# A change to a kernel

A Trainium2 kernel in raw Bass. Each change is traced through the code before it is run; then its result is given, and at the end why.

## The inputs

From the reference program:

~~~python
D_MODEL = 2048
BATCH = 1
SEQ = 128
DEPTH = 2
DEC_BATCH = 1
DEC_SEQ = 128
PAST_LEN = 128
GRID_W = 64
N_MIXERS = 2
N_HEADS = 16
HEAD_DIM = D_MODEL // N_HEADS
NA_ROWS_MAX = 8
NA_COLS = 16
RPB_R = 2 * NA_ROWS_MAX - 1
RPB_C = 2 * NA_COLS - 1
S5_CH = 16
S5_GROUPS = D_MODEL // S5_CH
S5_P = 64
Q_BLOCK = 128
EPS = 1e-6
DT_MIN = 0.001
DT_MAX = 0.1
kernel_name = "hybrid_na_s5_prefix_denoise_step"
_drawn_inputs = setup_inputs
def setup_inputs(seed: int = 0) -> dict:
    key = jax.random.key(seed)
    ks = jax.random.split(key, 32)
    f32 = jnp.float32
    d = D_MODEL
    sd = d ** -0.5
    def nrm(k, shape, s=1.0):
        return jax.random.normal(k, shape, f32) * s
    n_idx = jnp.arange(S5_P, dtype=f32)
    return {
        "x_prompt": nrm(ks[0], (BATCH, SEQ, d)),
        "x_sample": nrm(ks[1], (DEC_BATCH, DEC_SEQ, d)),
        "cache_l0_k": nrm(ks[2], (DEC_BATCH, PAST_LEN, N_HEADS, HEAD_DIM)),
        "cache_l0_v": nrm(ks[3], (DEC_BATCH, PAST_LEN, N_HEADS, HEAD_DIM)),
        "state_l1_s5": nrm(ks[4], (DEC_BATCH, 2, 2, S5_GROUPS, S5_P), 0.5),
        "c": nrm(ks[5], (DEC_BATCH, d)),
        "c_ctx": nrm(ks[6], (d,)),
        "l0_norm_g": 1.0 + nrm(ks[7], (d,), 0.1),
        "l0_w_ada": nrm(ks[8], (d, 3 * d), 0.5 * sd),
        "l0_b_ada": nrm(ks[9], (3 * d,), 0.01),
        "l0_w_in": nrm(ks[10], (d, 4 * d), sd),
        "l0_rpb": nrm(ks[11], (N_HEADS, RPB_R, RPB_C), 0.1),
        "l0_w_out": nrm(ks[12], (d, d), sd),
        "l1_norm_g": 1.0 + nrm(ks[13], (d,), 0.1),
        "l1_w_ada": nrm(ks[14], (d, 3 * d), 0.5 * sd),
        "l1_b_ada": nrm(ks[15], (3 * d,), 0.01),
        "l1_w_in": nrm(ks[16], (d, 2 * d), sd),
        "l1_a_re": -0.5 + nrm(ks[17], (2, S5_GROUPS, S5_P), 0.01),
        "l1_a_im": jnp.pi * n_idx + nrm(ks[18], (2, S5_GROUPS, S5_P), 0.01),
        "l1_log_dt": jax.random.uniform(ks[19], (2, S5_GROUPS), f32,
                                        minval=math.log(DT_MIN), maxval=math.log(DT_MAX)),
        "l1_b_re": nrm(ks[20], (2, S5_GROUPS, S5_P, S5_CH), (2.0 * S5_CH) ** -0.5),
        "l1_b_im": nrm(ks[21], (2, S5_GROUPS, S5_P, S5_CH), (2.0 * S5_CH) ** -0.5),
        "l1_c_re": nrm(ks[22], (2, S5_GROUPS, S5_CH, S5_P), (2.0 * S5_P) ** -0.5),
        "l1_c_im": nrm(ks[23], (2, S5_GROUPS, S5_CH, S5_P), (2.0 * S5_P) ** -0.5),
        "l1_d": nrm(ks[24], (d,)),
        "l1_w_glu": nrm(ks[25], (d, d), sd),
        "l1_b_glu": nrm(ks[26], (d,), 0.01),
        "l1_w_out": nrm(ks[27], (d, d), sd),
        "final_norm_g": 1.0 + nrm(ks[28], (d,), 0.1),
    }
def setup_inputs(seed=0):
    import zlib
    import numpy as np
    out = dict(_drawn_inputs(seed))
    spreads = {}
    factors = {'cache_l0_k': 2.937,
     'l0_b_ada': 4.257,
     'l0_rpb': 64.0,
     'l1_b_ada': 3.047,
     'l1_a_re': 20.615,
     'l1_b_glu': 64.0,
     'l1_c_re': 3.219,
     'l1_c_im': 3.234}
    for name, (base, spread) in spreads.items():
        noise = np.random.default_rng([zlib.crc32(name.encode()), seed]).standard_normal(out[name].shape)
        drawn = base * np.exp(spread * noise) if base else spread * noise
        out[name] = __import__('jax').numpy.asarray(drawn.astype(out[name].dtype))
    for name, factor in factors.items():
        out[name] = (out[name] * factor).astype(out[name].dtype)
    return out
~~~

## The kernel

This version passes the check below. Parts that the changes do not touch are left out, as marked.

~~~python
import math
from contextlib import ExitStack
import concourse.bass as bass
from concourse import mybir
import numpy as np
F32 = mybir.dt.float32
F32R = mybir.dt.float32r
ALU = mybir.AluOpType
ACT = mybir.ActivationFunctionType
AX = mybir.AxisListType.X
P = 128
D = 2048
KT = D // P
NS = 2
BN = 512
CK = 4
NCK = KT // CK
NH = 16
HB = BN // P
EPS = 1e-6
QSCALE = float(P) ** -0.5
GRID_W, NA_COLS, NA_ROWS = 64, 16, 8
NEG = -1e30
S5G, S5P, S5C = 128, 64, 16
CH = 4
NCH = P // CH
M2 = NS * NCH
NW = 4
NR = 16
GW = 2 * NR
NDL = 2 * CH - 1
NQ = 4 * NW
GQ = 2 * NR // 4
B_IN0, B_OUT0, B_IN1, B_GLU, B_OUT1, B_END = 0, 16, 20, 28, 32, 36
A_EARLY = 8
UB = 2 * NCK
NU = B_END * UB
AHEAD = 3
TG = KT // 2
STAGES = (B_IN0, B_OUT0, B_IN1, B_GLU, B_OUT1)
def table_units(n):
    if n < 3:
        return ((3, 9, 6, 11, 12), (11, 14, 14, 19, 20), (17, 21, 20, 27, 28))[n]
    if n < 12:
        steps = ((1, 5, 4, 8, 9), (10, 14, 13, 17, 18), (17, 21, 20, 27, 28))[n % 3]
        return tuple(UB * 4 * (n // 3) + u for u in steps)
    steps = ((2, 6, 5, 9, 10), (8, 12, 11, 15, 16), (16, 20, 19, 22, 23), (22, 26, 25, 28, 29))[n - 12]
    return tuple(UB * B_OUT0 + u for u in steps)
ROUND = 1.5 * 2.0 ** 23
TWO_PI_HI = 6.28125
TWO_PI_LO = 2 * math.pi - TWO_PI_HI
def ada_beside(b):
    if 2 <= b < 14:
        return 8 + b - 2
    if B_OUT0 <= b < B_OUT0 + 4:
        return 20 + b - B_OUT0
    return None
B_PAIR = B_GLU
ORDER_AT = tuple(UB * (B_IN1 + 1 + w) + 4 for w in range(NW))
U_AT = tuple(x + 2 for x in ORDER_AT)
TICK, TICKS2, PER_UNIT = 1.11, 1.85, 2.8
def scan_plan():
    sums, starts, ends, ticks = [U_AT[0] + 2, U_AT[1] + 2, None, None], [None] * NW, [None] * NW, {}
    done, room = [0] * NW, 0.0
    for k in range(sums[0], UB * B_END):
        room = min(room + PER_UNIT, 2 * PER_UNIT)
        while True:
            due = [w for w in range(NW) if sums[w] is not None and k >= sums[w] + 4 and done[w] < NCH]
            cost = TICKS2 if len(due) == 2 else TICK
            if not due or room < cost:
                break
            room -= cost
            ticks.setdefault(k, []).append([(w, done[w]) for w in due])
            for w in due:
                starts[w] = k if done[w] == 0 else starts[w]
                done[w] += 1
                if done[w] == NCH:
                    ends[w] = k + 1
                    if w + 2 < NW:
                        sums[w + 2] = k + 2
        room = 0.0 if not due else room
    return tuple(sums), tuple(ends), ticks
S_AT, HY_AT, SCAN = scan_plan()
Y_AT = tuple(x + (4 if w < 2 else 3) for w, x in enumerate(HY_AT))
X_AT = {226: 3, 230: 4, 231: 5, 234: 6, 235: 7}
YZ_AT = (230, 231, 235, 236)
BT_FROM = 84
def place(k):
    for first in (B_IN0, B_PAIR):
        j = k - UB * first
        if 0 <= j < 2 * UB:
            return first + j // 2 % 2, 2 * (j // 4) + j % 2
    return k // UB, k % UB
def w_slot(g):
    if g < 6:
        return g % 2, g // 2 + 1
    return (g % 4, g // 4 + 2) if g % 4 < 2 else (g % 4, 8 + (g - 6) // 4 + 1)
def c_slot(n):
    return (n % 2, n // 2 + 1) if n < 8 else (n % 4, n // 4 + (3 if n % 4 < 2 else -1))
def s5_at(starts, n, k):
    return next(((w, k - x) for w, x in enumerate(starts) if 0 <= k - x < n), None)
def quarters_at(starts, k):
    return [(w, q) for w, x in enumerate(starts) for q in range(4) if x + (q // 2 if w == NW - 1 else q) == k]
def ahead(k):
    b, u = k // UB, k % UB
    if k < 2 * UB:
        return ()
    if b in (B_PAIR, B_PAIR + 1):
        return (X_AT[k],) if k in X_AT else ()
    return (u + AHEAD,) if b in STAGES and u + AHEAD < TG else ()
def q_at(hb):
    return (1, 3) if hb else (2, 1)
def k_at(hb):
    return (2, 3) if hb else (2, 2)
def stage(k):
    return max(i for i, b in enumerate(STAGES) if UB * b <= k)
def is_gate(a):
    return a % 12 >= 8
def fins(b):
    return sum(1 + is_gate(ada_beside(x)) for x in range(b) if ada_beside(x) is not None)
def fin_bank(b):
    return 4 if b == B_IN1 else 7
def ada_order(b):
    return sum(ada_beside(x) is not None for x in range(b))
def build(nc, d):
    with ExitStack() as ctx:
        K = 1024
        def at(name, shape, off, dt=F32):
            return nc.alloc_sbuf_tensor_at(name, shape, dt, offset=16512 + off)
        def sem(name):
            return ctx.enter_context(nc.semaphore(name))
# ... lines 132 to 137 left out
        X = at("X", [P, NS, D], 112 * K)
        gate = at("gate", [P, NS, D], 128 * K)
        WA = at("WA", [P, NS, D], 144 * K)
# ... lines 141 to 185 left out
        sb = at("sb", [P, 2, NCH, 2, 2 * GW], 112 * K)
        ub = [at(f"ub{i}", [P, NS, BN], (148 + 8 * i) * K) for i in range(2)]
        utf = at("utf", [P, NW, NR, M2], ar)
        hy = [at(f"hy{i}", [P, 2, 8, NCH, NS], x) for i, x in enumerate((ar + 16 * K, ar + 20 * K, ar + 24 * K, m + 8 * K))]
        u2p = at("u2p", [P, 8, 2 * CH * S5C], ar + 24 * K)
        h0 = at("h0", [P, NW, 2, 2 * GW], ar + 28 * K)
        fs = at("fs", [P, 2, S5G], ar + 30 * K)
        fso = at("fso", [P, 2, P], ar + 24 * K)
        u2 = at("u2", [P, CH, 2, P], m + 8 * K)
        ys = at("ys", [P, CH, NR * S5C], m + 12 * K)
        Y = at("Y", [P, NS, D], 48 * K)
        bglu = at("bglu", [P, D], ar)
        gfin = at("gfin", [P, D], ar + 8 * K)
        tg = at("tg", [P, 4, BN], ar + 16 * K)
        ps = ctx.enter_context(nc.psum_tensor("ps", [P, 8, BN], F32))
        band_d = nc.dram_tensor("band_scratch", (NW, 4, 4, 2, S5C, NDL * S5C), F32).ap()
        bt_d = nc.dram_tensor("btab_scratch", (NW, P, NR * 2 * P), F32).ap()
        ct_d = nc.dram_tensor("ctab_scratch", (NW, P, 4, 2 * CH * GQ * S5C), F32).ap()
        u_d = nc.dram_tensor("u_scratch", (NS * P, D), F32).ap()
        x_keep = nc.dram_tensor("x_keep", (P, NS * D), F32).ap()
        gate_keep = nc.dram_tensor("gate_keep", (P, NS * D), F32).ap()
        y_d = nc.dram_tensor("y_scratch", (NS * P, D), F32).ap()
        s_const, s_pole, s_x = sem("const_in"), sem("poles_in"), sem("x_in")
        s_parb, s_parc = sem("b_params_in"), sem("c_params_in")
        s_raw = [sem(f"raw_in{i}") for i in range(4)]
        s_araw = [sem(f"araw_in{i}") for i in range(2)]
        s_hi, s_lo, s_wused = sem("w_hi"), sem("w_lo"), sem("w_used")
        s_ada0, s_ada1 = sem("ada_early_used"), sem("ada_used")
        s_cz, s_cond, s_adasb = sem("cond_zero"), sem("cond_ready"), sem("ada_sb")
        s_adaE, s_adaEout = sem("ada_early_fin"), sem("ada_early_out")
        s_adafin, s_adaout, s_bg = sem("ada_fin"), sem("ada_out"), sem("bgate_in")
        s_evA, s_evV = sem("acc_evacuated_act"), sem("acc_evacuated_dve")
        s_tp, s_taff, s_xhi, s_xlo = sem("t_pe"), sem("t_affine"), sem("x_hi"), sem("x_lo")
        s_dve, s_pool = sem("dve_order"), sem("pool_order")
        s_ang, s_exp, s_pow = sem("s5_angles"), sem("s5_exp"), sem("s5_powers")
        s_pwb, s_pwc = sem("b_powers"), sem("c_powers")
        s_btm, s_btT, s_bs = sem("b_table"), sem("b_tr"), sem("b_staged")
        s_bsout = [sem(f"b_stored{i}") for i in range(2)]
        s_ctm, s_ends, s_bbm = sem("c_table"), sem("c_ends"), sem("bb_ready")
        s_ctout, s_dm, s_f = sem("c_stored"), sem("skip_in"), sem("s5_factors")
        s_band, s_bandsb, s_bandd, s_bandout = sem("band_pe"), sem("band_sb"), sem("band_d"), sem("band_stored")
        s_attin, s_kvout = sem("att_in"), sem("kv_out")
        s_qT, s_qTsb, s_kT, s_kTsb = sem("qT_pe"), sem("qT_sb"), sem("kT_pe"), sem("kT_sb")
        s_sc, s_sub, s_prob = sem("scores"), sem("scores_shifted"), sem("probs")
        s_pT, s_pTsb, s_pv, s_og = sem("pT_pe"), sem("pT_sb"), sem("pv"), sem("gated_o")
        s_x2in, s_stat, s_rstd = sem("x_again"), sem("square_sums"), sem("rstd")
        s_xn, s_xnv, s_xg, s_finA = sem("x_normed"), sem("x_normed_dve"), sem("x_times_g"), sem("final_act")
        s_ubout = [sem(f"u_stored{i}") for i in range(2)]
        s_u2, s_u2p = sem("u2_in"), sem("u2_ordered")
        s_uT, s_uTsb = sem("uT_pe"), sem("uT_sb")
        s_bt = [sem(f"btab_in{i}") for i in range(4)]
        s_kept, s_back = sem("x_gate_kept"), sem("x_gate_back")
        s_hyf, s_factors = sem("hy_forward"), sem("scan_factors")
        s_ct = [sem(f"ctab_in{i}") for i in range(4)]
        s_kd, s_h0, s_tact = sem("kd_in"), sem("h0_in"), sem("t_affine_act")
        s_S, s_Ssb = sem("S_pe"), sem("S_sb")
        s_scan, s_hy, s_y, s_ysb = sem("scan"), sem("hy"), sem("y_pe"), sem("y_sb")
        s_yout, s_yin = sem("y_stored"), [sem(f"y_in{i}") for i in range(NW)]
        s_yz = sem("y_times_z")
        s_fsT, s_fso = sem("fin_T"), sem("fin_sb")
# ... lines 246 to 249 left out
        def wait_evacuated(eng, b):
            if b < B_OUT0:
                eng.wait_ge(s_evA, NS * (b + 1))
            elif b < B_IN1:
                eng.wait_ge(s_evV, NS * (b - B_OUT0 + 1))
            elif b < B_GLU:
                eng.wait_ge(s_evA, NS * (B_OUT0 + b - B_IN1 + 1))
            else:
                eng.wait_ge(s_evV, NS * (B_IN1 - B_OUT0 + b - B_GLU + 1))
        def early_bank(c, half):
            return ((4, 0), (1, 3))[c][half] if c < 2 else 4
        def x_bank(n):
            return 5 + (n % 2 if n < TG else n % 3)
        def early_slot(e):
            i = e % 4
            return (raw[:, 2 + i], s_raw[2 + i]) if i < 2 else (araw[:, i - 2], s_araw[i - 2])
        def chain(eng, s):
            n = [0]
            def mark(ins):
                n[0] += 1
                ins.then_inc(s, 1)
                eng.wait_ge(s, n[0])
            return mark
        @block.sync
        def _(sp):
            for name, dst in (("condT", condT), ("ident", ident), ("selbc", selbc),
                              ("sel2", sel2), ("bT", bT), ("gT", gT)):
                sp.dma_start(dst[:], d[name]).then_inc(s_const, 16)
            def b_table_quarter(n):
                if n == 0:
                    for half in range(2):
                        sp.wait_ge(s_bsout[half], 16 * NQ)
                    sp.wait_ge(s_ctout, 16 * NQ)
                    sp.wait_ge(s_bandout, 128 * NW)
                if n >= 4:
                    sp.wait_ge(s_S, n - 3)
                sp.dma_start(btab[:, n % 4].rearrange("p r i c -> p (r i c)"),
                             bt_d[n // 4, :, n % 4 * 4 * 2 * P:(n % 4 + 1) * 4 * 2 * P]).then_inc(s_bt[n % 4], 16)
            for g in range(B_END * NCK):
                b, u = place(2 * g)
                c = u // 2
                for n in range(NQ):
                    if g == (BT_FROM if n < 4 else (S_AT[n // 4 - 1] + n % 4 + 8) // 2):
                        b_table_quarter(n)
                for e in {0: range(0, 16), 2: range(16, 24), 4: range(24, 32)}.get(g, ()):
                    if e >= 4:
                        sp.wait_ge(s_ada0, e - 3)
                    dst, landed = early_slot(e)
                    sp.dma_start(dst, d["wada"][e // 8 + 4 * (e // 4 % 2), :, e % 4]).then_inc(landed, 16)
                if 2 <= g < 6:
                    sp.wait_ge(s_wused, 2 * (g - 1))
                elif 6 <= g < 8:
                    sp.wait_ge(s_ada0, A_EARLY * NCK - 3 + g - 6)
                elif g >= 8:
                    sp.wait_ge(s_wused, 2 * (g - 3))
                slot = w_slot(g)[0]
                sp.dma_start(raw[:, slot], d["w"][b, :, c]).then_inc(s_raw[slot], 16)
                if g == 7:
                    for c in range(2):
                        sp.wait_ge(s_ada0, A_EARLY * NCK - 1 + c)
                        sp.dma_start(araw[:, c], d["wada"][ada_beside(2), :, c]).then_inc(s_araw[c], 16)
                b, half = (g // NCK - 1, 1) if g % NCK == 1 else (g // NCK, 0)
                if g % 2 == 1 and (b, half) > (2, 0) and ada_beside(b) is not None:
                    for c in (2 * half, 2 * half + 1):
                        n = NCK * ada_order(b) + c
                        if n >= 2:
                            sp.wait_ge(s_ada1, n - 1)
                        sp.dma_start(araw[:, n % 2], d["wada"][ada_beside(b), :, c]).then_inc(s_araw[n % 2], 16)
            for c in range(NCK):
                sp.wait_ge(s_finA, c + 1)
                sp.wait_ge(s_fin, c + 1)
                cols = slice(c * BN, (c + 1) * BN)
                sp.dma_start(d["y"][:, :, cols].rearrange("s p c -> p s c"), X[:, :, cols]).then_inc(s_out, 16)
            sp.wait_ge(s_out, 64)
        @block.gpsimd
        def _(pool):
# ... lines 326 to 334 left out
            def b_inputs(n):
                a = apw[:, :, :, n * GQ:(n + 1) * GQ]
                pool.dma_start(par[:, 0:2], d["par"][n, :, 0:2]).then_inc(s_parb, 16)
                pool.wait_ge(s_pow, 1)
                seq(nc.gpsimd.tensor_copy(pw[fwd, 0], a[fwd][:, :, ::-1][:, :, 1:CH + 1]))
                nc.gpsimd.tensor_copy(pw[bwd, 0], a[bwd][:, :, 0:CH]).then_inc(s_pwb, 1)
                pool.wait_ge(s_pwb, n + 1)
            def c_inputs(n):
                a = apw[:, :, :, n * GQ:(n + 1) * GQ]
                pool.dma_start(par[:, 2:4], d["par"][n, :, 2:4]).then_inc(s_parc, 16)
                seq(nc.gpsimd.tensor_copy(pw[fwd, 1], a[fwd][:, :, 1:CH + 1]))
                nc.gpsimd.tensor_copy(pw[bwd, 1], a[bwd][:, :, ::-1][:, :, 0:CH]).then_inc(s_pwc, 1)
                pool.wait_ge(s_pwc, n + 1)
# ... lines 348 to 374 left out
            def store_bands(w):
                pool.wait_ge(s_bandd, 4 * (w + 1))
                for j in range(4):
                    for e in range(2):
                        p0 = 32 * j + 16 * e
                        pool.dma_start(band_d[w, :, j, e].rearrange("q c k -> c q k"),
                                       bands[p0:p0 + 16, :, e].rearrange("p q k c -> p q (k c)")).then_inc(s_bandout, 16)
            def gate_bias(i):
                pool.dma_start(bgate[:], d["bgate"][i].partition_broadcast(P)).then_inc(s_bg, 16)
            def attention_inputs(hb):
                for name, dst in (("bias", bias_b), ("kcT", kc_b), ("vc", vc_b)):
                    pool.dma_start(dst[:], d[name][hb]).then_inc(s_attin, 16)
# ... lines 387 to 389 left out
            for hb in range(NH // HB):
# ... lines 391 to 393 left out
                if hb == 2:
                    pool.wait_ge(s_adaout, 8)
                    gate_bias(4)
                quarter(3 * hb)
# ... lines 398 to 400 left out
                if hb == 1:
                    pool.wait_ge(s_adaout, 4)
                    gate_bias(2)
                quarter(3 * hb + 1)
                if hb == 1:
                    pool.wait_ge(s_adaout, 6)
                    gate_bias(3)
                pool.wait_ge(s_evA, NS * (4 * hb + 2))
                pool.dma_start(d["new_k"][:, hb * BN:(hb + 1) * BN], qkvz[:, 1, 0]).then_inc(s_kvout, 16)
                quarter(3 * hb + 2)
                pool.wait_ge(s_evA, NS * (4 * hb + 3))
                pool.dma_start(d["new_v"][:, hb * BN:(hb + 1) * BN], qkvz[:, 2, 0]).then_inc(s_kvout, 16)
                if hb == 0:
                    pool.wait_ge(s_adaout, 2)
                    gate_bias(1)
            pool.wait_ge(s_og, 8)
# ... lines 417 to 420 left out
            for i in range(1, 4):
                quarter(12 + i)
                pool.wait_ge(s_adaout, 16 + 2 * i)
                gate_bias(4 + i)
            store_bands(NW - 1)
            for half in range(2):
                pool.wait_ge(s_bsout[half], 16 * NQ)
            for w in range(NW):
                for src, dst, ri, sign in ((0, 0, 0, 1.0), (0, 1, 1, 1.0), (1, 0, 1, -1.0), (1, 1, 0, 1.0)):
# ... lines 430 to 432 left out
                    if (w, src, dst) != (NW - 1, 1, 1):
                        seq(last)
            last.then_inc(s_factors, 1)
            pool.wait_ge(s_factors, 1)
            pool.wait_ge(s_bandout, 128 * NW)
            pool.dma_start(h0[:], d["h0"]).then_inc(s_h0, 16)
            pool.wait_ge(s_x2, 4 * NS)
            pool.dma_start(x_keep, X[:].rearrange("p s c -> p (s c)")).then_inc(s_kept, 16)
            pool.wait_ge(s_adaout, fins(B_END))
            pool.dma_start(gate_keep, gate[:].rearrange("p s c -> p (s c)")).then_inc(s_kept, 16)
            def c_table_quarter(n):
                if n >= 2:
                    pool.wait_ge(s_y, n - 1 if n < 10 else max(8, n - 3))
                slot = c_slot(n)[0]
                pool.dma_start(ctab[slot][:].rearrange("p i t g c -> p (i t g c)"), ct_d[n // 4, :, n % 4]).then_inc(s_ct[slot], 16)
            def local_table(w):
                if w >= 1:
                    pool.wait_ge(s_y, 4 * w)
                for e in range(2):
                    for s in range(CH):
                        p0 = e * CH * S5C + s * S5C
                        k0 = (CH - 1 - s) * S5C
                        pool.dma_start(kd[p0:p0 + S5C],
                                       band_d[w, :, :, e].rearrange("q j c k -> c (q j) k")[:, :, k0:k0 + 64]).then_inc(s_kd, 16)
            def store_u(w):
                wait_evacuated(pool, B_IN1 + w)
                for st in range(NS):
                    pool.dma_start(u_d[st * P:(st + 1) * P, w * BN:(w + 1) * BN], ub[w % 2][:, st]).then_inc(s_ubout[w % 2], 16)
                pool.wait_ge(s_ubout[w % 2], 32 * (w // 2 + 1))
            def load_u(w):
                if w >= 1:
                    pool.wait_ge(s_u2p, 2 * w)
                for gh in range(2):
                    for st in range(NS):
                        src = u_d[st * P:(st + 1) * P, w * BN:(w + 1) * BN]
                        pool.dma_start(u2[gh * M2 + st:(gh + 1) * M2:NS],
                                       src.rearrange("(k t) (e g c) -> k t e g c", t=CH, e=2, g=2)[:, :, :, gh]).then_inc(s_u2, 16)
                pool.wait_ge(s_u2, 64 * (w + 1))
            def load_y(w):
                pool.wait_ge(s_yout, 64 * (w + 1))
                cols = slice(w * BN, (w + 1) * BN)
                pool.dma_start(Y[:, :, cols], y_d[:, cols].rearrange("(s p) c -> p s c", s=NS)).then_inc(s_yin[w], 16)
            for w in range(NW):
                store_u(w)
                load_u(w)
                if w == 1:
                    local_table(0)
                    c_table_quarter(0)
                    c_table_quarter(1)
            for n in range(2, 8):
                c_table_quarter(n)
                if n % 4 == 1:
                    local_table(n // 4)
            pool.wait_ge(s_S, 4 * NW)
            load_y(0)
            for n in range(8, 12):
                c_table_quarter(n)
            local_table(2)
            load_y(1)
            for n in range(12, 16):
                c_table_quarter(n)
            local_table(3)
            load_y(2)
            pool.wait_ge(s_hy, 12)
# ... lines 497 to 510 left out
        def _(pe):
            mm = nc.tensor.matmul
            tr = nc.tensor.transpose
            def ada_chunk(bank, rhs, c):
                for j in range(CK):
                    last = mm(ps[32 * j:32 * j + 32, bank], cT32[:, c * CK + j], rhs[:, j * BN:(j + 1) * BN],
                              start=c == 0, stop=c == NCK - 1)
                return last
            def ada_columns(a, out):
                for i in range(4):
                    last = mm(out[:, 2 * i:2 * i + 2], adasb[:, a % 2, i * P:(i + 1) * P], sel2[:],
                              start=True, stop=True)
                return last
            pe.wait_ge(s_const, 16 * 6)
            pe.wait_ge(s_cond, 1)
            def ada_early(c, j):
                for i in (j, j + 1):
                    half, part = i // NCK, i % NCK
                    if part == 0 and c >= 2:
                        pe.wait_ge(s_adasb, 2 * c + half if half else 1 if c == 2 else 2 * c)
                    src, landed = early_slot(8 * c + i)
                    pe.wait_ge(landed, 16 * (2 * c + half + 1))
                    ada_chunk(early_bank(c, half), src, part).then_inc(s_ada0, 1)
            def early_columns(c):
                if c >= 1:
                    pe.wait_ge(s_adaEout, c)
                pe.wait_ge(s_adasb, 2 * c + 2)
                for half in range(2):
                    last = ada_columns(half, ps[:, 7, 16 * c + 8 * half:16 * c + 8 * half + 8])
                last.then_inc(s_adaE, 1)
            def early_tiles(c):
                for g in (2 * c, 2 * c + 1):
                    transposed(0, g)
# ... lines 544 to 603 left out
            def unit(k0, b, u):
# ... lines 605 to 617 left out
                last.then_inc(s_wused, 1)
            def q_or_k(src, dst_bank, s):
                for st in range(NS):
                    for h in range(HB):
                        last = tr(ps[:, dst_bank + st, h * P:(h + 1) * P], src[:, st, h * P:(h + 1) * P], ident[:])
                last.then_inc(s, 1)
            def attention(hb, b, u):
# ... lines 625 to 639 left out
                if (j, u) == (2, 7):
                    pe.wait_ge(s_kTsb, 2 * (hb + 1))
                    pe.wait_ge(s_bs, 2 * (3 * hb + 3))
                    pe.wait_ge(s_attin, 48 * (hb + 1))
                    pe.wait_ge(s_adaout, fins(b))
                    for h in range(HB):
                        c = slice(h * P, (h + 1) * P)
# ... lines 647 to 650 left out
                if (j, u) == (3, 6):
                    pe.wait_ge(s_prob, 3 * (hb + 1))
                    pe.wait_ge(s_bandd, 3 * hb + 3)
                    pe.wait_ge(s_adaout, fins(b))
                    for i in range(3):
                        for h in range(HB):
# ... lines 657 to 668 left out
            def modulation(b, u):
# ... lines 670 to 672 left out
                if a0 is not None and u == first:
                    pe.wait_ge(s_adasb, A_EARLY + ada_order(b))
                    if fins(b - 1) > 0:
                        pe.wait_ge(s_adaout, fins(b - 1))
                    if b % 4 == 3 and b < B_OUT0:
                        pe.wait_ge(s_sub, 3 * (b // 4 + 1))
# ... lines 679 to 685 left out
                if a0 is not None and u == first + 2 and is_gate(a0):
                    pe.wait_ge(s_adaout, fins(b - 1) + 1)
                    mm(ps[:, fin_bank(b)], selbc[:, 1], adasb[:, a0 % 2], start=True, stop=True).then_inc(s_adafin, 1)
                if a1 is not None and u % 4 == 3:
# ... lines 690 to 695 left out
            def s5_transposed(w):
                pe.wait_ge(s_u2p, 2 * (w + 1))
                if w == 0:
                    pe.wait_ge(s_adaout, fins(B_END))
                else:
                    pe.wait_ge(s_uTsb, 2 * w)
                for i in range(2):
                    for v in range(4):
                        last = tr(ps[:, 5 + i, v * P:(v + 1) * P], u2p[:, 4 * i + v], ident[:])
                    last.then_inc(s_uT, 1)
# ... lines 706 to 720 left out
            def y_bank(n):
                return ps[:, 6 if n < 8 else 4, 0:4 * M2]
# ... lines 723 to 798 left out
        def _(act):
# ... lines 800 to 802 left out
            af(cT32[:, :, 0:NS], condT[:], ACT.Silu).then_inc(s_cond, 1)
            def square_sums(src, c, junk, before, added=None):
                for st in range(NS):
                    if added is not None:
                        act.wait_ge(s_x2, NS * added + st + 1)
                    if before + st > 0:
                        act.wait_ge(s_stat, before + st)
                    af(junk(st), src[:, st, c * BN:(c + 1) * BN], ACT.Square,
                       accum_out=stat[:, 24 + NS * c + st:25 + NS * c + st]).then_inc(s_stat, 1)
            def junk_bank(st):
                return ps[:, 2]
            def junk_wa(st):
                return WA[:, st, 0:BN]
            def root(i):
                act.wait_ge(s_rstd, 2 * i + 1)
                af(stat[:, 8 * i + 4:8 * i + 6], stat[:, 8 * i + 2:8 * i + 4], ACT.Sqrt).then_inc(s_stat, 1)
                act.wait_ge(s_rstd, 2 * i + 2)
            def scale_rows(i, src, dst, blocks):
                for c in blocks:
                    cols = slice(c * BN, (c + 1) * BN)
                    for st in range(NS):
                        last = af(dst[:, st, cols], src[:, st, cols], ACT.Copy, scale=stat[:, 8 * i + 6 + st:8 * i + 7 + st])
                    last.then_inc(s_xn, 1)
# ... lines 826 to 831 left out
            def adasb_early(c, half):
                act.wait_ge(s_ada0, NCK * (2 * c + half + 1))
                if c >= 1:
                    act.wait_ge(s_adaE, c)
                af(adasb[:, half], ps[:, early_bank(c, half)], ACT.Copy).then_inc(s_adasb, 1)
# ... lines 837 to 862 left out
            def split(k):
                g = k // 2
                slot, loads = w_slot(g)
                act.wait_ge(s_raw[slot], 16 * loads)
                if k >= 4:
                    act.wait_ge(s_wused, k - 3)
                src = raw[:, slot, (k % 2) * 2 * BN:(k % 2 + 1) * 2 * BN]
                af(whi[:, k % 4].rearrange("p k c -> p (k c)"), src, ACT.Copy).then_inc(s_hi, 1)
            def high(i, g):
                n = TG * i + g
# ... lines 873 to 876 left out
                elif i in (0, 2):
                    if i == 0:
                        act.wait_ge(s_adaEout, g // 2 + 1)
                    if i == 2 and g == 1:
                        act.wait_ge(s_adaout, fins(B_OUT0))
                    for k in range(2):
                        for st in range(NS):
# ... lines 884 to 890 left out
            def evacuate_in0(b):
# ... lines 892 to 903 left out
                for st in range(NS):
                    af(qkvz[:, j, st], ps[:, 2 * (b % 2) + st], ACT.Silu if j == 3 else ACT.Copy).then_inc(s_evA, 1)
            def attention(hb, j, u):
                if (j, u) == q_at(hb):
# ... lines 908 to 916 left out
                        af(kT[:, st], ps[:, 5 + st], ACT.Copy).then_inc(s_kTsb, 1)
                if (j, u) == (3, 1):
                    for i in range(3):
                        act.wait_ge(s_sub, 3 * hb + i + 1)
                        af(pr[:, i], pr[:, i], ACT.Exp).then_inc(s_prob, 1)
                if (j, u) == (3, 6):
                    act.wait_ge(s_pT, hb + 1)
                    if hb >= 1:
                        act.wait_ge(s_pv, hb)
                    for i in range(3):
                        af(pT[:, i], ps[:, 5 + i], ACT.Copy).then_inc(s_pTsb, 1)
            def s5_ordered(w):
                act.wait_ge(s_u2, 64 * (w + 1))
                if w >= 1:
                    act.wait_ge(s_uT, 2 * w)
                for e in range(2):
                    dst = u2p[:].rearrange("p v (e t c) -> p v e t c", e=2, t=CH)[:, :, e]
                    af(dst, u2[:, :, e].rearrange("p t (v c) -> p v t c", c=S5C), ACT.Copy).then_inc(s_u2p, 1)
            def s5_transposed(w, i):
                act.wait_ge(s_uT, 2 * w + i + 1)
                dst = utf[:, w].rearrange("p (g v) m -> p v g m", g=2)[:, 4 * i:4 * i + 4]
                af(dst, ps[:, 5 + i].rearrange("p (v g m) -> p v g m", v=4, g=2), ACT.Copy).then_inc(s_uTsb, 1)
            def s5_sums(w, q):
                n = 4 * w + q
                act.wait_ge(s_S, n + 1)
# ... lines 942 to 953 left out
            def s5_entering(w, q):
                n = 4 * w + q
                act.wait_ge(s_scan, w + 1)
                if n == 2:
                    act.wait_ge(s_uT, 2 * NW)
                    act.wait_ge(s_u2p, 2 * NW)
                if n >= 4:
                    act.wait_ge(s_y, n - 3)
# ... lines 962 to 967 left out
                nc.scalar.copy(fwd[:, :, :, 1:NCH], src[0:S5P])
                nc.scalar.copy(bwd[:, :, :, 0:NCH - 1], src[S5P:P, :, :, ::-1]).then_inc(s_hy, 1)
            def s5_outputs(w, q):
                n = 4 * w + q
# ... lines 972 to 977 left out
                if q == 3:
                    act.wait_ge(s_ysb, n + 1)
                    for e in range(2):
                        c0 = w * BN + e * 256
                        for st in range(NS):
                            act.dma_start(y_d[st * P:(st + 1) * P, c0:c0 + 256].rearrange("(k t) c -> k t c", t=CH),
                                          ys[e * M2 + st:(e + 1) * M2:NS]).then_inc(s_yout, 16)
            def s5_beside(k):
                if k in ORDER_AT:
# ... lines 987 to 1000 left out
            def early_tiles(c):
                for g in (2 * c, 2 * c + 1):
                    high(0, g)
# ... lines 1004 to 1013 left out
            for k in range(NU):
# ... lines 1015 to 1019 left out
                if u == 0 and ada_beside(b - 1) is not None:
                    a = ada_beside(b - 1)
                    act.wait_ge(s_ada1, NCK * ada_order(b))
                    if ada_order(b) > 2:
                        act.wait_ge(s_adafin, fins(b - 1))
                    af(adasb[:, a % 2], ps[:, 4], ACT.Copy).then_inc(s_adasb, 1)
                if b < B_OUT0:
# ... lines 1027 to 1036 left out
                    split(k + 4)
                if k + 1 == UB * B_OUT1:
                    for g in range(AHEAD):
                        high(STAGES.index(b + 1), g)
                if u == UB - 1:
                    if b < B_GLU and not B_OUT0 <= b < B_IN1:
                        act.wait_ge(s_wused, k + 1)
                    if b < B_OUT0:
                        evacuate_in0(b)
                    if B_IN1 <= b < B_IN1 + NW:
                        w = b - B_IN1
                        if w >= 2:
                            act.wait_ge(s_ubout[w % 2], 32 * (w // 2))
                        for st in range(NS):
                            af(ub[w % 2][:, st], ps[:, 2 * (b % 2) + st], ACT.Copy).then_inc(s_evA, 1)
                    if b == B_IN1 + NW:
                        for i in range(2):
                            act.wait_ge(s_ubout[i], 32 * NW // 2)
                    if B_IN1 + NW <= b < B_GLU:
                        c0 = (b - B_IN1 - NW) * BN
                        for st in range(NS):
                            af(WA[:, st, c0:c0 + BN], ps[:, 2 * (b % 2) + st], ACT.Silu).then_inc(s_evA, 1)
                    if B_OUT0 <= b < B_IN1 or b >= B_OUT1:
                        n = b - B_OUT0 if b < B_IN1 else 4 + b - B_OUT1
                        if b % 4 == 3:
                            af(unused[:], ident[:, 0:1], ACT.Sqrt)
                        square_sums(X, b % 4, junk_wa, 9 * (1 + n // 4) + NS * (n % 4), n)
                    if b == B_IN1 - 1:
                        act.wait_ge(s_stat, 17)
                        root(1)
                        scale_rows(1, X, WA, (0, 2))
                    if B_GLU <= b < B_OUT1:
                        for st in range(NS):
                            n = NS * (b - B_GLU) + st
                            act.wait_ge(s_evV, NS * (B_IN1 - B_OUT0) + n + 1)
                            if n >= 2:
                                act.wait_ge(s_g, n - 1)
                            af(tg[:, 2 + st], tg[:, st], ACT.Sigmoid).then_inc(s_gsig, 1)
                    if k + 1 in (UB * B_OUT0, UB * B_IN1, UB * B_GLU):
                        for g in range(AHEAD):
                            high(STAGES.index((k + 1) // UB), g)
# ... lines 1078 to 1084 left out
        def _(dve):
# ... lines 1086 to 1100 left out
            def mean_squares(i):
                ss_, ms, root, inv = (stat[:, 8 * i + j:8 * i + j + 2] for j in (0, 2, 4, 6))
                dve.wait_ge(s_stat, 9 * i + 8)
                seq(nc.vector.tensor_reduce(ss_, stat[:, 24:32].rearrange("p (c s) -> p s c", s=NS), AX, ALU.add))
                ts(ms, ss_, 1.0 / D, EPS, ALU.mult, ALU.add).then_inc(s_rstd, 1)
                dve.wait_ge(s_stat, 9 * i + 9)
                nc.vector.reciprocal(inv, root).then_inc(s_rstd, 1)
# ... lines 1108 to 1154 left out
            def b_table(n, ri):
                def times(dst, power, v):
                    return tt(dst.rearrange("p (g t c) -> p g t c", t=CH, c=S5C),
                              power.rearrange("p t g -> p g t").unsqueeze(3).to_broadcast([P, GQ, CH, S5C]),
                              v.unsqueeze(2).to_broadcast([P, GQ, CH, S5C]), ALU.mult)
                out = bt[:, ri].rearrange("p g k -> p (g k)")
                times(out, pw[:, 0, 0], bb[:, ri])
                seq(times(m2[:], pw[:, 0, 1], bb[:, 1 - ri]))
                tt(out, out, m2[:], ALU.add if ri else ALU.subtract).then_inc(s_btm, 1)
                dve.wait_ge(s_btm, 2 * n + ri + 1)
# ... lines 1165 to 1171 left out
                def times(dst, power, v):
                    return tt(dst.rearrange("p (t g c) -> p t g c", t=CH, c=S5C),
                              power.unsqueeze(3).to_broadcast([P, CH, GQ, S5C]),
                              v.unsqueeze(1).to_broadcast([P, CH, GQ, S5C]), ALU.mult)
# ... lines 1176 to 1184 left out
            def add_diagonals(n):
                dve.wait_ge(s_bandsb, n + 1)
                dve.wait_ge(s_dm, 16 * (n // 4 + 1))
                diag = bands[:, n % 4, :, CH - 1]
                back = ps[:, 5, P:2 * P].rearrange("p (e k c) -> p e k c", e=2, c=S5C)[:, :, CH - 1]
                seq(tt(diag, diag, back, ALU.add))
                tt(diag, diag, dm[:, n % 4], ALU.add).then_inc(s_bandd, 1)
            def tables(k):
                for n in range(NQ):
                    units = table_units(n)
                    if k == units[0]:
                        b_bar(n)
                    for ri in range(2):
                        if k == units[0] + 1 + ri:
                            b_table(n, ri)
                        if k == units[2] + ri:
                            c_table(n, ri)
                    if k == units[4]:
                        add_diagonals(n)
            def shift_or_scale(src, lay, a0, kt0, nk, done):
                nb = (nk + 3) // 4
                for isc in range(2):
# ... lines 1207 to 1219 left out
            def split(k):
                g = k // 2
                slot = w_slot(g)[0]
                dve.wait_ge(s_hi, k + 1)
                src = raw[:, slot, (k % 2) * 2 * BN:(k % 2 + 1) * 2 * BN]
                tt(wlo[:, slot, k % 2].rearrange("p k c -> p (k c)"), src,
                   whi[:, k % 4].rearrange("p k c -> p (k c)").bitcast(F32), ALU.subtract).then_inc(s_lo, 1)
            def modulated(i, g):
                n = TG * i + g
                lay = i // 2
                dve.wait_ge(s_tp, n + 1)
                for k in range(2):
                    for st in range(NS):
                        kt = 2 * g + k
                        x = ps[:, x_bank(n), (2 * k + st) * P:(2 * k + st + 1) * P]
                        last = ts(x, x, gsT[:, lay, kt, st:st + 1], shT[:, lay, kt, st:st + 1], ALU.mult, ALU.add)
                last.then_inc(s_taff, 1)
            def low(i, g):
                n = TG * i + g
                dve.wait_ge(s_xhi, n + 1)
                tt(xlo[:, 2 * g:2 * g + 2].rearrange("p k s c -> p (k s c)"), ps[:, x_bank(n)],
                   xhi[:, 2 * g:2 * g + 2].rearrange("p k s c -> p (k s c)").bitcast(F32), ALU.subtract).then_inc(s_xlo, 1)
            def by_head(x):
                return x.rearrange("p (h c) -> p h c", h=HB)
            def over_keys(x):
                return x.unsqueeze(2).to_broadcast([P, HB, P])
# ... lines 1246 to 1274 left out
            def modulation(b, u):
# ... lines 1276 to 1279 left out
                part = (u - first) // 2
                dve.wait_ge(s_adafin, fins(b - 1) + part + 1)
                i = a0 % 4
                if is_gate(a0):
                    dve.wait_ge(s_bg, 16 * (4 * (a0 // 12) + i + 1))
                    if a0 >= 12:
                        wait_evacuated(dve, b - 1)
                    tt(gate[:, part, i * BN:(i + 1) * BN], ps[:, fin_bank(b)], bgate[:], ALU.add).then_inc(s_adaout, 1)
                else:
                    val = ps[:, fin_bank(b), 0:4 * NS].rearrange("p (k s) -> p k s", s=NS)
                    scale = a0 % 12 >= 4
                    shift_or_scale((None, val) if scale else (val, None), a0 // 12, a0 - 4 * scale, 4 * i, 4, s_adaout)
            def residual(b, lay, buf):
                c0 = b % 4 * BN
                dve.wait_ge(s_wused, UB * (b + 1))
                for st in range(NS):
                    tt(buf[:, st], ps[:, 2 * (b % 2) + st], gate[:, st, c0:c0 + BN], ALU.mult).then_inc(s_evV, 1)
                wait_evacuated(dve, b)
                for st in range(NS):
                    tt(X[:, st, c0:c0 + BN], X[:, st, c0:c0 + BN], buf[:, st], ALU.add).then_inc(s_x2, 1)
                dve.wait_ge(s_x2, NS * (b % 4 + 1 + 4 * lay))
            def scan(*steps):
                chains = []
                for w, k in steps:
                    if k == 0:
                        dve.wait_ge(s_Ssb, 4 * 4 * (w + 1))
                        if w == 0:
                            dve.wait_ge(s_h0, 16)
                            dve.wait_ge(s_factors, 1)
                    now = h0[:, w] if k == 0 else sb[:, w % 2, k - 1]
                    t = t12[:, w % 2]
# ... lines 1311 to 1317 left out
            def scanned(w):
                fin = sb[:, w % 2, NCH - 1].rearrange("p i (r e s) -> p i e r s", e=2, s=NS)
                for e in range(2):
                    g0 = w * GW + e * NR
                    last = nc.vector.tensor_copy(fs[:, :, g0:g0 + NR], fin[:, :, e, :, 0])
                last.then_inc(s_scan, 1)
            def s5_beside(k):
                for due in SCAN.get(k, ()):
                    scan(*due)
                    for w, step in due:
                        if step == NCH - 1:
                            scanned(w)
            def early_tiles(c):
                dve.wait_ge(s_adaE, c + 1)
                cols = [ps[:, 7, 16 * c + 8 * i:16 * c + 8 * i + 8].rearrange("p (k s) -> p k s", s=NS) for i in range(2)]
                shift_or_scale(cols, 0, c, 4 * c, 4, s_adaEout)
                dve.wait_ge(s_adaEout, c + 1)
                modulated(0, 2 * c)
                for g in (2 * c, 2 * c + 1):
                    low(0, g)
# ... lines 1338 to 1423 left out
_OUTS = {"y": (NS, P, D), "new_k": (P, D), "new_v": (P, D), "new_state": (2, 2, S5G, S5P)}
def _blocks(w):
    n = w.shape[1] // BN
    v = w.reshape(NCK, CK, P, n, BN).transpose(3, 2, 0, 1, 4)
    return v.reshape(n, P, NCK, CK * BN)
def _quarters(a):
    v = a.reshape(P, NW, 2, 4, 4, -1).transpose(0, 1, 3, 4, 2, 5)
    return v.reshape(a.shape)
# ... lines 1432 to 1473 left out
    st = i["state_l1_s5"][0].reshape(2, 2, NW, 2, NR, S5P)
# ... lines 1475 to 1478 left out
def kernel(**inputs):
# ... lines 1480 to 1483 left out
    d = {name: nc.dram_tensor("in_" + name, a.shape, mybir.dt.from_np(a.dtype), kind="ExternalInput").ap()
         for name, a in arrays.items()}
    for name, shape in _OUTS.items():
        d[name] = nc.dram_tensor("out_" + name, shape, F32, kind="ExternalOutput").ap()
# ... lines 1488 to 1493 left out
~~~

## The check

Each version is built for the chip and then run in the instruction-level simulator with its race detector on. The run must end, and the outputs must be finite and agree with the reference within bounds. A version can fail by a data race, a semaphore race, a deadlock, NaN or inf, wrong values, a read of memory that it has not written, or a refusal by the build. The simulator fills memory that was never written with NaN and refuses most reads of bytes that still belong to an earlier tile. The race detector takes semaphore waits and drains, with what follows from them, as order. Queue order serves between TensorE's matmuls and transposes, except in the row-tile case below; on another engine it does not order a compute instruction's write after an earlier compute instruction's read, whatever the distance. It also counts as data races, when nothing orders them, two engines on one PSUM bank and 32-partition quadrant, reads included; two matmuls from different row tiles of one tiling mode into one bank and quadrant; and two Pool instructions in which different Q7 cores both read or both write the same 16 partitions, the cores being counted from each operand's start partition. A wait on an engine's compute instruction covers its earlier compute instructions. Most reads of SBUF or PSUM bytes last written under another tensor's name are refused, padding included.

## Change 1, to the kernel above

~~~diff
--- before.py
+++ after.py
@@ -57,7 +57,7 @@
     return None
 B_PAIR = B_GLU
 ORDER_AT = tuple(UB * (B_IN1 + 1 + w) + 4 for w in range(NW))
-U_AT = tuple(x + 2 for x in ORDER_AT)
+U_AT = tuple(x + 1 for x in ORDER_AT)
 TICK, TICKS2, PER_UNIT = 1.11, 1.85, 2.8
 def scan_plan():
     sums, starts, ends, ticks = [U_AT[0] + 2, U_AT[1] + 2, None, None], [None] * NW, [None] * NW, {}
@@ -201,7 +201,6 @@
         band_d = nc.dram_tensor("band_scratch", (NW, 4, 4, 2, S5C, NDL * S5C), F32).ap()
         bt_d = nc.dram_tensor("btab_scratch", (NW, P, NR * 2 * P), F32).ap()
         ct_d = nc.dram_tensor("ctab_scratch", (NW, P, 4, 2 * CH * GQ * S5C), F32).ap()
-        u_d = nc.dram_tensor("u_scratch", (NS * P, D), F32).ap()
         x_keep = nc.dram_tensor("x_keep", (P, NS * D), F32).ap()
         gate_keep = nc.dram_tensor("gate_keep", (P, NS * D), F32).ap()
         y_d = nc.dram_tensor("y_scratch", (NS * P, D), F32).ap()
@@ -230,7 +229,6 @@
         s_pT, s_pTsb, s_pv, s_og = sem("pT_pe"), sem("pT_sb"), sem("pv"), sem("gated_o")
         s_x2in, s_stat, s_rstd = sem("x_again"), sem("square_sums"), sem("rstd")
         s_xn, s_xnv, s_xg, s_finA = sem("x_normed"), sem("x_normed_dve"), sem("x_times_g"), sem("final_act")
-        s_ubout = [sem(f"u_stored{i}") for i in range(2)]
         s_u2, s_u2p = sem("u2_in"), sem("u2_ordered")
         s_uT, s_uTsb = sem("uT_pe"), sem("uT_sb")
         s_bt = [sem(f"btab_in{i}") for i in range(4)]
@@ -285,6 +283,17 @@
                     sp.wait_ge(s_S, n - 3)
                 sp.dma_start(btab[:, n % 4].rearrange("p r i c -> p (r i c)"),
                              bt_d[n // 4, :, n % 4 * 4 * 2 * P:(n % 4 + 1) * 4 * 2 * P]).then_inc(s_bt[n % 4], 16)
+            def spread_u(w):
+                if w == 0:
+                    sp.wait_ge(s_adaout, fins(B_END))
+                else:
+                    sp.wait_ge(s_u2p, 2 * w)
+                for st in range(NS):
+                    sp.wait_ge(s_evA, NS * (B_OUT0 + w) + st + 1)
+                    for t in range(CH):
+                        src = ub[w % 2][t:P:CH, st].rearrange("k (e g c) -> k e g c", e=2, g=2)
+                        for gh in range(2):
+                            sp.dma_start(u2[gh * M2 + st:(gh + 1) * M2:NS, t], src[:, :, gh]).then_inc(s_u2, 16)
             for g in range(B_END * NCK):
                 b, u = place(2 * g)
                 c = u // 2
@@ -304,6 +313,9 @@
                     sp.wait_ge(s_wused, 2 * (g - 3))
                 slot = w_slot(g)[0]
                 sp.dma_start(raw[:, slot], d["w"][b, :, c]).then_inc(s_raw[slot], 16)
+                for w in range(NW):
+                    if g == NCK * (B_IN1 + w + 1) + 3:
+                        spread_u(w)
                 if g == 7:
                     for c in range(2):
                         sp.wait_ge(s_ada0, A_EARLY * NCK - 1 + c)
@@ -454,34 +466,15 @@
                         k0 = (CH - 1 - s) * S5C
                         pool.dma_start(kd[p0:p0 + S5C],
                                        band_d[w, :, :, e].rearrange("q j c k -> c (q j) k")[:, :, k0:k0 + 64]).then_inc(s_kd, 16)
-            def store_u(w):
-                wait_evacuated(pool, B_IN1 + w)
-                for st in range(NS):
-                    pool.dma_start(u_d[st * P:(st + 1) * P, w * BN:(w + 1) * BN], ub[w % 2][:, st]).then_inc(s_ubout[w % 2], 16)
-                pool.wait_ge(s_ubout[w % 2], 32 * (w // 2 + 1))
-            def load_u(w):
-                if w >= 1:
-                    pool.wait_ge(s_u2p, 2 * w)
-                for gh in range(2):
-                    for st in range(NS):
-                        src = u_d[st * P:(st + 1) * P, w * BN:(w + 1) * BN]
-                        pool.dma_start(u2[gh * M2 + st:(gh + 1) * M2:NS],
-                                       src.rearrange("(k t) (e g c) -> k t e g c", t=CH, e=2, g=2)[:, :, :, gh]).then_inc(s_u2, 16)
-                pool.wait_ge(s_u2, 64 * (w + 1))
             def load_y(w):
                 pool.wait_ge(s_yout, 64 * (w + 1))
                 cols = slice(w * BN, (w + 1) * BN)
                 pool.dma_start(Y[:, :, cols], y_d[:, cols].rearrange("(s p) c -> p s c", s=NS)).then_inc(s_yin[w], 16)
-            for w in range(NW):
-                store_u(w)
-                load_u(w)
-                if w == 1:
-                    local_table(0)
-                    c_table_quarter(0)
-                    c_table_quarter(1)
-            for n in range(2, 8):
+            pool.wait_ge(s_u2p, 2)
+            local_table(0)
+            for n in range(8):
                 c_table_quarter(n)
-                if n % 4 == 1:
+                if n == 5:
                     local_table(n // 4)
             pool.wait_ge(s_S, 4 * NW)
             load_y(0)
@@ -926,7 +919,9 @@
                     for i in range(3):
                         af(pT[:, i], ps[:, 5 + i], ACT.Copy).then_inc(s_pTsb, 1)
             def s5_ordered(w):
-                act.wait_ge(s_u2, 64 * (w + 1))
+                act.wait_ge(s_u2, 16 * 16 * (w + 1))
+                if w == 0:
+                    act.wait_ge(s_factors, 1)
                 if w >= 1:
                     act.wait_ge(s_uT, 2 * w)
                 for e in range(2):
@@ -1046,12 +1041,11 @@
                     if B_IN1 <= b < B_IN1 + NW:
                         w = b - B_IN1
                         if w >= 2:
-                            act.wait_ge(s_ubout[w % 2], 32 * (w // 2))
+                            act.wait_ge(s_u2, 16 * 16 * (w - 1))
                         for st in range(NS):
                             af(ub[w % 2][:, st], ps[:, 2 * (b % 2) + st], ACT.Copy).then_inc(s_evA, 1)
                     if b == B_IN1 + NW:
-                        for i in range(2):
-                            act.wait_ge(s_ubout[i], 32 * NW // 2)
+                        act.wait_ge(s_u2, 16 * 16 * NW)
                     if B_IN1 + NW <= b < B_GLU:
                         c0 = (b - B_IN1 - NW) * BN
                         for st in range(NS):
~~~

### Trace

1. The hunks in order.
 - `U_AT` moves from `x + 2` to `x + 1`; `S_AT`, `HY_AT`, `SCAN` and `Y_AT` derive from it.
 - DRAM `u_d` and semaphores `s_ubout` go.
 - SP gains `spread_u(w)`: 16 SBUF-to-SBUF DMAs from `ub[w % 2]` to `u2` on `s_u2`.
 - The SP loop calls it at `g == NCK * (B_IN1 + w + 1) + 3`.
 - Pool loses `store_u` and `load_u`; it now waits `s_u2p >= 2`, then issues `local_table(0)` and the C quarters.
 - ACT `s5_ordered` waits 256 per window, plus `s_factors` for w = 0.
 - ACT waits on `s_u2` before rewriting `ub` or `WA`.

2. Schedule. `ORDER_AT` = 172, 180, 188, 196 and `U_AT` becomes 173, 181, 189, 197. Before the first due tick `room` is reset to 0 on every trip, so the plan should shift rigidly. By hand for the old code: ticks start at k = 180; two per unit then three, 20 done after 187; pairs from 188; w = 0 ends in unit 195, so `ends[0]` = 196 and `sums[2]` = 197. Continuing gives old `S_AT` = (176, 184, 197, 207), `HY_AT` = (196, 206, 219, 227), `Y_AT` = (200, 210, 222, 230). New: (175, 183, 196, 206), (195, 205, 218, 226), (199, 209, 221, 229). Every entry is one less and none is None.

3. Does a fixed table now clash? `X_AT` and `YZ_AT` stay. `YZ_AT` consumers sit on semaphores `s_yin`, which are only produced earlier. The last y quarters move from units 230, 231 to 229, 230, and use bank 4 (`6 if n < 8 else 4`), whereas `x_bank` for stage 3 gives 5, 6 or 7. `s5_entering` for n = 2 is now at k = 197 and needs `s_uT >= 8` (PE at 197) and `s_u2p >= 8` (ACT at 196, one unit before). PE at 197 needs only ACT's ordering at 196 and the transposed evacuation of window 2. No cycle among the printed lines; the `s5_beside` body is partly left out.

4. B quarters on SP depend on `S_AT`. n = 4..7: `(175 + n % 4 + 8) // 2` gives g = 91, 92, 92, 93, waiting `s_S` 1, 2, 3, 4, met at units 175 to 178. Is SP then blocking weights that those units need? Weight g = 91 serves unit 182, split by ACT about k = 178, and SP needs only unit 175 to pass. For n = 7, g = 93 serves unit 186, split at 182, after unit 178. n = 8..11 fall at 95, 96, 96, 97, waiting for units 183 to 186; g = 97 is split at about 190. n = 12..15 fall at 102, 102, 103, 103, waiting for 196 to 199; g = 102 is split at 200. Each wait is met before the weight behind it is needed.

5. Index map of the new DMAs. The old source was row `(k t)`, column `(e g c)`, fixed g, into `u2[partition, t, e, c]`. New source: `ub[w % 2][t:P:CH, st]` is 32 partitions t, t+4, ..., by 512; split into e = 2, g = 2, c = 128 and indexed at gh it is [32, 2, 128]. Destination `u2[gh * M2 + st:(gh + 1) * M2:NS, t]` is also [32, 2, 128]. Ends: gh = 0, st = 0 gives 0, 2, ..., 62; gh = 1, st = 1 gives 65, ..., 127. Token k*4 + t lands at partition gh*64 + 2k + st, slot t, as before. The sixteen DMAs cover all 128 partitions, four t and 256 columns exactly once.
 Are strided partitions legal for a DMA? The Trainium skill's DMA page warns that partitions must come from dim 0 only. Both sides step partitions in dim 0 alone, and later dims remain inside the row. The map holds.

6. Counts. 2 * 4 * 2 = 16 DMAs of 16 make 256 per window, matching `16 * 16 * (w + 1)`. Could window 1 help meet the wait of window 0? `spread_u(1)` begins with `s_u2p >= 2`, which ACT raises only after its 256 wait. So the full count is exactly one window's DMAs each time, and the warning that an intermediate count proves nothing about particular bytes does not bite.

7. Reads and rewrites of `ub`. The wait `NS * (B_OUT0 + w) + st + 1` for w = 0 is 33, then 34: thirty-two increments from blocks 0..15, then one per `af(ub...)`. Right copy, right half. ACT rewrites `ub[0]` at w = 2 after `s_u2 >= 256` and `ub[1]` at w = 3 after 512: both name the window two before. `WA` overlaps `ub`; at block 24 ACT waits 1024, all four windows, before the first Silu store.
 Rewrites of `u2`: window w waits `s_u2p >= 2 * w`, both ordering copies of window w - 1. Closed by `sp.wait_ge(s_u2p, 2 * w)`.

8. Deadlock. `spread_u(0)` runs after weight g = 87, which waits `s_wused >= 168`. Evacuation of block 20 is at ACT k = 167, whose lookahead split is unit 171, g = 85: already issued. The final `s_adaout` needs the modulation within block 20 and Pool's bias DMAs, neither of which needs a later weight. `spread_u(3)`, g = 99, needs `s_u2p >= 6`, ACT k = 188; unit 192 uses weight 96, issued earlier. Weight 100 is split at 196. ACT's 1024 at k = 199 follows its ordering at 188. No cycle.

9. First write of `u2` at `m + 8 * K`. Formerly Pool's program order preceded it, including factors, `s_bandout`, `s_bsout` and `s_adaout`. Which of these are lost? SP at g = 84 runs `b_table_quarter(0)` with `s_bsout`, `s_ctout` and `s_bandout` complete, and then waits `s_adaout`; 84 precedes 87. Only the factor arithmetic is no longer ahead of the `u2` write. Its operands are in omitted lines 430 to 432, and nothing printed puts them at `m + 8 * K`. `u2p` at `ar + 24 * K` is covered by ACT's new `s_factors` wait. That wait cannot stall in a loop: the factors follow completed stores and do not need ACT beyond block 20.

10. Pool's earlier C and local loads. Reading `ct_d` needs `s_ctout`, which Pool does not wait for itself in the printed lines. `s_u2p >= 2` follows `s_u2 >= 256`, whose DMAs SP issued after its `s_ctout` wait; the order carries. `band_d` is covered by Pool's own `s_bandout` wait. Were `kd` or the `ctab` slots relying on the lost wait for block 21's evacuation? Their addresses are in omitted lines. `s_u2p >= 2` is at ACT k = 172, after stage 2's last preparation, so no printed earlier user remains. Slot reuse is still by `s_y`: quarter 2 waits 1, quarter 5 waits 4, and `local_table(1)` still follows n = 5.

11. Removed names: `u_d` and `s_ubout` appear in no remaining printed line; their removed uses are all in the diff.

12. Weighing. The riskiest new access is the SP write of `u2` for window 0 into recycled memory, closed on the printed side by `s_bandout`, `s_bsout`, `s_ctout` and `sp.wait_ge(s_adaout, fins(B_END))`. The residual doubt is the hidden placement around the factor arithmetic, where a data race would show. Layout, counts and waits all agree, so a pass is forecast.

Verdict before the run: it passes the check (chance of passing: 77 in 100).

### Result

The version passed the check. It also gave the right result on a Trainium2 chip.

## Why change 1 passed

A near version failed with a data race:

~~~text
RaceCondition: Single-core race (core 0)
WRITE(u2p_112) without proper synchronization with prior op READ(apw_90) which is Pool instruction #297, but this WRITE is only synchronized with Pool instructions through #276.
Prior Instruction I-1327 :  PL TensorScalarPtr wait:S[pool_order]>=124 out=[dt.float32@coef_60_set+640:[[1024, 128], [1, 64]]] in=[dt.float32@apw_90_set+1216:[[1280, 128], [1, 32], [0, 2]], -1] op0=AluOpType.mult reverse0=False op1=AluOpType.bypass reverse1=False apply_transpose=False is_tensor_scalar_addr=False is_scalar_tensor_tensor=False is_tensor_tensor_scan=False negate_second_output=False  update:S[pool_order]++1
[cut]
~~~

From that version to this one:

~~~diff
--- before.py
+++ after.py
@@ -921,4 +921,6 @@
             def s5_ordered(w):
                 act.wait_ge(s_u2, 16 * 16 * (w + 1))
+                if w == 0:
+                    act.wait_ge(s_factors, 1)
                 if w >= 1:
                     act.wait_ge(s_uT, 2 * w)
~~~

The weakest place is ACT's first write of `u2p` (at `ar + 24 * K`), which reuses memory that Pool's scan-factor arithmetic may still be reading. In the kernel before the change, Pool itself waited `pool.wait_ge(s_factors, 1)` and only then ran `store_u` and `load_u`. ACT's wait on `s_u2` therefore followed the factors.

The change moves those loads to SP, whose `spread_u` never waits on `s_factors`. A full `s_u2` count then says nothing about the factors. `s5_ordered` restores the order with `if w == 0:` and `act.wait_ge(s_factors, 1)`.

The near version lacks just those two lines. Its message names WRITE(u2p_112) against READ(apw_90) by Pool instruction #297, with order only through #276. I-1327, a multiply from `apw_90` into `coef_60`, is likely one of the factor steps; their lines and the address of `apw` are left out.

The rule comes from the message: a write needs semaphore order after an earlier read of the same bytes by another engine. The last factor step increments `s_factors`, and a wait on an engine's compute instruction covers its earlier compute instructions. Later windows follow window 0 on ACT.

The trace in hindsight. The forecast was right. Step 9 decided it: it noted that the factor arithmetic lost its old place ahead of the loads, and closed `u2p` with ACT's `s_factors` wait. Step 12 ranked the `u2` write as riskiest, while the near run failed on `u2p`. Steps 9 and 10 rested on left-out factor operands and the addresses of `kd` and `ctab`, step 3 on the partly printed `s5_beside`. The pass settles those doubts for the simulator, and the chip run gave the right result.

To carry over. When loads move from one queue to another, list every wait that the old queue had passed before issuing them, and check that each consumer relying on the load's semaphore still gets that order, above all where its output reuses memory the old engine was reading.
